# A change to a kernel

A Trainium2 kernel in raw Bass. Each change is traced through the code before it is run; then its result is given, and at the end why.

## The inputs

From the reference program:

~~~python
D_MODEL = 1024
BATCH = 1
SEQ = 256
DEPTH = 2
GRID_W = 64
CTX_LEN = 256
HEAD_DIM = 64
N_HEADS_TOTAL = D_MODEL // HEAD_DIM
A_HEADS = N_HEADS_TOTAL // 2
A_KV_HEADS = A_HEADS // 4
A_REP = A_HEADS // A_KV_HEADS
B_HEADS = N_HEADS_TOTAL // 4
C_HEADS = N_HEADS_TOTAL // 4
DIFF_DIM = HEAD_DIM // 2
WIN_H_MAX = 8
WIN_W = 16
Q_BLOCK = 128
FFN_DIM = ((8 * D_MODEL // 3 + 127) // 128) * 128
ROPE_THETA = 10000.0
EPS = 1e-6
IN_SIZES = (A_HEADS * HEAD_DIM, A_KV_HEADS * HEAD_DIM, A_KV_HEADS * HEAD_DIM,
            B_HEADS * HEAD_DIM, B_HEADS * HEAD_DIM, B_HEADS * HEAD_DIM,
            C_HEADS * HEAD_DIM, C_HEADS * HEAD_DIM, C_HEADS * HEAD_DIM)
IN_COLS = A_HEADS * HEAD_DIM + 2 * A_KV_HEADS * HEAD_DIM + 3 * B_HEADS * HEAD_DIM + 3 * C_HEADS * HEAD_DIM
N_META = 16
BLOCK = 128
N_PAD = BLOCK - N_META
FOX_HEADS = 8
FOX_HEAD_DIM = D_MODEL // 16
FOX_WIDTH = FOX_HEADS * FOX_HEAD_DIM
GLA_HEADS = 4
GLA_WIDTH = D_MODEL // 2
GLA_DK = GLA_DV // 2
def setup_inputs(seed=0):
    out = dict(first_inputs(seed))
    for name, value in second_inputs(seed + 1).items():
        if name != "x":
            out[name + "_2"] = value
    return out
def setup_inputs(seed=0):
    import zlib
    import numpy as np
    out = dict(_drawn_inputs(seed))
    spreads = {}
    factors = {'g_norm1': 8.0,
     'gq_a': 8.0,
     'gk_a': 8.0,
     'gq_b': 8.0,
     'gk_b': 8.0,
     'rpb_b': 8.0,
     'gq_c': 8.0,
     'gk_c': 8.0,
     'lambda_q1': 6.446,
     'lambda_k1': 5.477,
     'lambda_q2': 5.983,
     'lambda_k2': 3.208,
     'g_subln': 22.815,
     'g_norm2': 5.505,
     'conv_b': 5.971,
     'g_gla_out_2': 95.966,
     'g_post_ffn1_2': 24.032,
     'g_pre_ffn2_2': 22.549,
     'g_post_ffn2_2': 45.577,
     'w_alpha_up_2': 4.149,
     'b_alpha_2': 8.0,
     'b_f_2': 64.0,
     'g_pre_ffn1_2': 8.0,
     'g_pre_mix_2': 8.0,
     'g_post_mix_2': 26.657}
    for name, (base, spread) in spreads.items():
        noise = np.random.default_rng([zlib.crc32(name.encode()), seed]).standard_normal(out[name].shape)
        drawn = base * np.exp(spread * noise) if base else spread * noise
        out[name] = __import__('jax').numpy.asarray(drawn.astype(out[name].dtype))
    for name, factor in factors.items():
        out[name] = (out[name] * factor).astype(out[name].dtype)
    return out
~~~

## The kernel

This version passes the check below. Parts that the changes do not touch are left out, as marked.

~~~python
import math
from contextlib import ExitStack
import numpy as np
import concourse.bass as bass
from concourse import mybir
F32 = mybir.dt.float32
F32R = mybir.dt.float32r
I32 = mybir.dt.int32
ALU = mybir.AluOpType
ACT = mybir.ActivationFunctionType
AX = mybir.AxisListType
P = 128
D = 1024
KT = D // P
FT = 22
TX = 256
TC = 256
T1 = TX + TC
# ... lines 19 to 22 left out
RING = 4
CH = KT * P
ADA_RING = 8
AHEAD = 3
GROUP = 3
X0 = T1 - TX
X2 = X0 - NMETA
BANK = 512
NADA = 6 * KT
# ... lines 32 to 40 stand in the diff
MIX_DENSE, MIX = 41, 49
FIRST_GV, FIRST_FV, FIRST_FQK, FIRST_GR, FIRST_GATE = 5, 9, 13, 21, 25
Z_AT, DIAG_AT, EDGE_AT, LEV_AT, FOX_AT, GLA_AT, SILU_AT = 4, 6, 9, 10, 16, 18, 31
FOX_PER, FOX_END = (3, 2), (12, 20)
# ... lines 45 to 57 left out
def mix_order():
    tail = [("fox", 0), ("dense", 33), ("fox", 1), ("dense", 34), ("fox", 2), ("dense", 35), ("fox", 3), ("dense", 36),
            ("gla", 0), ("dense", 37), ("gla", 1), ("dense", 38), ("dense", 39), ("gla", 2), ("dense", 40), ("gla", 3)]
    return [("dense", i) for i in range(33)] + tail
def first_chunk(j):
    return KT * (j % 2) + j // 2
class Step:
    def __init__(self, i, k, unroll):
        self.i, self.k, self.unroll, self.j = i, k, unroll, i * unroll + k
    def over(self, base, d):
        return self.i * (self.unroll // d) + (base + self.k) // d
def steps(eng, n, unroll, peel=0, tail=0):
    turns = n // unroll
    if turns - peel < 2:
        peel = turns
    for i in range(peel):
        for k in range(unroll):
            yield Step(i, k, unroll)
    if turns > peel:
        with eng.Fori(peel, turns - tail) as i:
            for k in range(unroll):
                yield Step(i, k, unroll)
        for i in range(turns - tail, turns):
            for k in range(unroll):
                yield Step(i, k, unroll)
    for k in range(n - turns * unroll):
        yield Step(turns, k, unroll)
# ... lines 85 to 87 left out
def plan():
# ... lines 89 to 98 left out
    stages, n0, g0 = {}, 0, 0
    for name, source, n, tiles in spec:
        stages[name] = Stage(name, source, n, tiles, n0, g0)
# ... lines 102 to 111 left out
def build_program(nc, io):
    stages, n_chunks = plan()
    row, n_rows = vector_rows()
    ctx = ExitStack()
    with ctx:
        top = [0]
        def sb(name, shape, dtype=F32, at=None):
            size = 4 * int(np.prod(shape[1:]))
            size = -(-size // 32) * 32
            if at is None:
                at = top[0]
                top[0] += size
            return nc.alloc_sbuf_tensor_at(name, [P] + list(shape[1:]), dtype, offset=base + at)
        slab_bytes = 212832
        slab = ctx.enter_context(nc.sbuf_tensor("slab", [P, slab_bytes // 4], F32))
        base = nc.sbuf_base - slab_bytes if nc.sbuf_base >= slab_bytes else 0
        xT = sb("xT", [P, KT, T1])
        h_at = top[0]
        hH = sb("hH", [P, KT, T1], F32R)
        hL = sb("hL", [P, KT, T1], F32R)
        raw = sb("raw", [P, RING, CH])
        wh = sb("wh", [P, RING, CH], F32R)
        wl = sb("wl", [P, RING, CH], F32R)
# ... lines 135 to 138 left out
        mod = sb("mod", [P, NADA, 2])
# ... lines 140 to 147 left out
        arena = top[0]
        actH = sb("actH", [P, FT, T1], F32R)
        actL = sb("actL", [P, FT, T1], F32R)
# ... lines 151 to 154 left out
        top[0] = ffn_top
# ... lines 156 to 158 left out
        top[0] = arena
        nh32 = sb("nh32", [P, KT, T1])
        top[0] = ffn_top + 4 * 2 * T1
        nsq = sb("nsq", [P, 2, T1])
        nrstd = sb("nrstd", [P, 2, T1])
# ... lines 164 to 176 stand in the diff
        qkL = nc.alloc_sbuf_tensor_at("qkL", [P, 13, T1], F32R, offset=base + top[0])
        qk = sb("qk", [P, 13, T1])
        swapH = sb("swapH", [P, T1], F32R)
# ... lines 180 to 182 left out
        csum = nc.alloc_sbuf_tensor_at("csum", [P, T1], F32, offset=base + top[0])
# ... lines 184 to 188 left out
        ada_rest = nc.alloc_sbuf_tensor_at("ada_rest", [P, 2, CH], F32, offset=base + top[0])
        ada_raw = nc.alloc_sbuf_tensor_at("ada_raw", [P, ADA_RING, CH], F32, offset=base + arena + 4 * KT * T1)
        assert arena + 4 * (KT * T1 + ADA_RING * CH) <= probs_at
# ... lines 192 to 194 left out
        top[0] = probs_at
# ... lines 196 to 204 left out
        top[0] = shared_top
        c_wide = sb("c_wide", [P, 2, 512])
        c_sums = sb("c_sums", [P, 2, 2 * NADA])
        fold = sb("fold", [P, 64])
        assert top[0] <= slab_bytes, top[0]
        top[0] = arena
        actH2 = sb("actH2", [P, FT, T2], F32R)
        actL2 = sb("actL2", [P, FT, T2], F32R)
# ... lines 213 to 221 left out
        top[0] = keep
        foxHL = nc.alloc_sbuf_tensor_at("foxHL", [P, 8, T2], F32R, offset=base + keep)
        qk2 = sb("qk2", [P, 12, T2])
        glaH = nc.alloc_sbuf_tensor_at("glaH", [P, 4, T2], F32R, offset=base + top[0])
        glaL = nc.alloc_sbuf_tensor_at("glaL", [P, 4, T2], F32R, offset=base + top[0] + 16 * T2)
# ... lines 227 to 232 left out
        top[0] = arena
# ... lines 234 to 241 left out
        assert arena + merged <= top[0] - 4 * T2 and top[0] <= arena + 4 * FT * T2
# ... lines 243 to 250 left out
        edge = nc.alloc_sbuf_tensor_at("edge", [P, 4, 2, P], F32, offset=base + top[0])
# ... lines 252 to 255 left out
        top[0] = fox_at
# ... lines 257 to 262 left out
        top[0] = max(mix_top, norm2_top, shared_top)
        assert top[0] <= slab_bytes, top[0]
        ps = ctx.enter_context(nc.psum_tensor("ps", [P, 8, BANK], F32))
        def sem(name):
            return ctx.enter_context(nc.semaphore(name))
        raw_loaded = [sem(f"raw_loaded{s}") for s in range(RING)]
        ada_loaded = [sem(f"ada_loaded{s}") for s in range(ADA_RING)]
        ada_rest_loaded = [sem(f"ada_rest_loaded{s}") for s in range(2)]
        weights_loaded = [sem(f"weights_loaded{slot}") for slot in range(2)]
# ... lines 272 to 278 stand in the diff
        ada_row_ready = sem("ada_row_ready")
        ada_turned = sem("ada_turned")
        h_split = sem("h_split")
# ... lines 282 to 348 left out
        actH_ready = sem("actH_ready")
# ... lines 350 to 414 left out
        before = None
# ... lines 416 to 493 left out
        def head_tiles(l):
            tq = T1 if l == 0 else TX
# ... lines 496 to 514 left out
        S = stages
# ... lines 516 to 526 left out
        def _(sp):
            sp.dma_start(rows_in[:], io["rows"].rearrange("(g p) c -> p g c", p=P)).then_inc(rows_loaded, 16)
            for j in range(ADA_FIRST):
                if j >= ADA_RING:
                    sp.wait_ge(ada_used, j - ADA_RING + 1)
                if j == RAW_AT:
                    for c in range(EARLY):
                        sp.wait_ge(l_split, c + 1)
                        sp.dma_start(raw[:, c, :], io["w_qk"][0, KT + c]).then_inc(raw_loaded[c], 16)
                sp.dma_start(ada_raw[:, j % ADA_RING, :], io["w_ada"][0, first_chunk(j)]).then_inc(ada_loaded[j % ADA_RING], 16)
            for st in stages.values():
                w = io[st.source[0]][st.source[1]]
                first = st.source[2] if len(st.source) > 2 else 0
                down = st.name.startswith("down")
                for s in steps(sp, st.n, 12 if down else RING):
                    if st.n0 == 0 and s.j < EARLY:
                        continue
                    slot = (st.n0 + s.k) % RING
                    sp.wait_ge(l_split, st.n0 + s.j + 1)
                    if down:
                        part = s.k % 3
# ... lines 548 to 552 left out
                    sp.dma_start(raw[:, slot, 0:size], src).then_inc(raw_loaded[slot], 16)
# ... lines 554 to 559 left out
        def _(pool):
            pool.dma_start(ident[:], io["ident"]).then_inc(tables_loaded, 16)
            for half in range(2):
                ks = slice(KT // 2 * half, KT // 2 * (half + 1))
                for dst, name in ((xT[:, ks, X0:T1], "xT"), (xT[:, ks, 0:TC], "ctxT")):
                    pool.dma_start(dst, io[name].rearrange("(k p) t -> p k t", p=P)[:, ks]).then_inc(x_loaded[half], 16)
            for l in range(2):
# ... lines 567 to 571 left out
                def attention_tables():
                    pool.dma_start(band[:], io["band"]).then_inc(attn_tables, 16)
                    for qt in range(2):
                        for r in range(2):
                            first = 3 - (2 * qt + r)
                            pool.dma_start(bias_b[64 * r:64 * r + 64, qt].rearrange("p h (k c) -> p h k c", c=64),
                                           io["rpb"][l, :, :, first:first + 4, :]).then_inc(attn_tables, 16)
# ... lines 579 to 582 left out
                pool.dma_start(blocks[:], io["blocks"]).then_inc(head_tables, 16)
                pool.dma_start(rope[:], io["rope"]).then_inc(head_tables, 16)
                if l == 0:
                    for j in range(ADA_FIRST, NADA):
                        if j >= ADA_FIRST + 2:
                            pool.wait_ge(ada_used, j - 1)
                        pool.dma_start(ada_rest[:, j % 2, :], io["w_ada"][0, j]).then_inc(ada_rest_loaded[j % 2], 16)
# ... lines 590 to 601 left out
                                                  ALU.mult)
                    last.then_inc(pair_scaled, 1)
                if l == 0:
# ... lines 605 to 631 stand in the diff
                pool.wait_ge(y_ready, y_tiles[f"down1_{l}"] + 8)
                for dst, name in ((mask[:, T2 - P:T2], "causal"), (lmask[:], "lmask"), (wal[32:48], "wal%d" % l)):
                    src = io["w_alpha"][l].rearrange("r (t c) -> r t c", c=P) if name.startswith("wal") else io[name]
# ... lines 635 to 644 left out
        def _(pe):
# ... lines 646 to 649 left out
            def tile_w(slot, t):
                return wh[:, slot, t * P:(t + 1) * P], wl[:, slot, t * P:(t + 1) * P]
            def first_group(st, high, low, base, src=(hH, hL), lo=0, T=T2, ks=range(KT)):
                tiles = [((st.n0 + c) % RING, (st.g0 + c) % 4) for c in range(GROUP)]
                for c, (slot, bank) in enumerate(tiles):
                    pe.wait_ge(l_split, RING + st.n0 + c + 1)
                    pe.wait_ge(bank_free[bank], (st.g0 + c) // 4 + 1)
                for k in ks:
                    pe.wait_ge(high, base + k + 1)
                    for slot, bank in tiles:
                        w_h, w_l = tile_w(slot, k)
                        pe.matmul(ps[:, bank, lo:T], w_h, src[0][:, k, lo:T], start=k == 0, stop=False)
                        pe.matmul(ps[:, bank, lo:T], w_l, src[0][:, k, lo:T], start=False, stop=False)
                    pe.wait_ge(low, base + k + 1)
                    for slot, bank in tiles:
                        last = pe.matmul(ps[:, bank, lo:T], tile_w(slot, k)[0], src[1][:, k, lo:T], start=False, stop=k == KT - 1)
                        if k == KT - 1:
                            last.then_inc(chunk_used, 1)
            def feature_major(st, T, src=(hH, hL), peel=0, after=None, skip=0, mid=None, lo=0):
                for s in steps(pe, st.n, RING, peel=max(peel, skip > 0)):
                    if isinstance(s.j, int) and s.j < skip:
                        continue
                    slot, bank = (st.n0 + s.k) % RING, (st.g0 + s.k) % 4
                    pe.wait_ge(l_split, RING + st.n0 + s.j + 1)
                    pe.wait_ge(bank_free[bank], s.over(st.g0, 4) + 1)
                    for k in range(KT):
                        last = product(ps[:, bank, lo:T], *tile_w(slot, k), src[0][:, k, lo:T], src[1][:, k, lo:T],
                                       k == 0, k == KT - 1)
                        if mid and isinstance(s.j, int) and s.j == skip and k == 5:
# ... lines 679 to 682 left out
            def token_major(st, tiles, hook):
                for i, (j, w) in enumerate(groups(st)):
                    slot, banks = (st.n0 + j) % RING, [(st.g0 + j + i) % 4 for i in range(w)]
# ... lines 686 to 688 left out
                    for t, t0 in enumerate(tiles):
                        out = ps[:, banks[t // 2 if w == 2 else 0], (t % (4 // w)) * w * P:(t % (4 // w) + 1) * w * P]
                        for k in range(KT):
                            b_h, b_l = wh[:, slot:slot + w, k * P:(k + 1) * P], wl[:, slot:slot + w, k * P:(k + 1) * P]
# ... lines 693 to 696 left out
            def ada_chunk(bank, t, chunk, pad):
                for k in range(KT):
                    j = 32 * (k % 4)
                    last = pe.matmul(ps[j:j + 32, bank, t * P:(t + 1) * P], pad[:, k, :], chunk[:, k * P:(k + 1) * P],
                                     start=k < 4, stop=k >= 4)
                last.then_inc(ada_used, 1)
            def turn_rows(bank, g, rows):
                for t in range(4):
                    last = pe.matmul(ps[:, bank, bass.ds(g * 8 + 2 * t, 2)], rows[:, t * P:(t + 1) * P], ada_sel[:],
                                     start=True, stop=True)
                last.then_inc(ada_turned, 1)
            def widen(s):
# ... lines 709 to 711 left out
                for v in range(2):
                    for j in range(4):
                        last = pe.transpose(ps[:, 4 + 2 * v, j * P:(j + 1) * P], c_turn[:, v, j, :], ident[:])
                    last.then_inc(c_turned, 1)
            def fold_sums():
                pe.wait_ge(fold_ready, 1)
                pe.wait_ge(c_summed, 2 * NADA)
                for g in range(2):
                    last = pe.matmul(ps[64 * g:64 * g + 64, 7, 0:2 * NADA], fold[:], c_sums[:, g, :], start=True, stop=True)
                last.then_inc(ada_turned, 1)
            def down(st, T, src, p0, lo=0):
                for s in steps(pe, st.n, 12):
                    slot, bank, part = (st.n0 + s.k) % RING, (st.g0 + s.k // 3) % 4, s.k % 3
                    pe.wait_ge(l_split, RING + st.n0 + s.j + 1)
                    if part == 0:
                        pe.wait_ge(bank_free[bank], s.i + (st.g0 + s.k // 3) // 4 + 1)
                    for k in range(DOWN_PARTS[part]):
                        kk = 8 * part + k
                        if s.k < 3 and (kk == 0 or kk >= FT - 2):
                            pe.wait_ge(actL_ready, p0 + (FT - 2 if kk == 0 else kk + 1))
                        last = product(ps[:, bank, lo:T], *tile_w(slot, k), src[0][:, kk, lo:T], src[1][:, kk, lo:T],
                                       kk == 0, kk == FT - 1)
# ... lines 734 to 744 left out
            def pair_attention(l):
# ... lines 746 to 785 left out
                n, tq = len(run), T1 if l == 0 else TX
# ... lines 787 to 818 left out
            for l in range(2):
                tq = T1 if l == 0 else TX
# ... lines 821 to 823 left out
                else:
                    pe.wait_ge(silu_c_ready, 1)
                    for j in range(ADA_FIRST):
                        g, slot = j // 4, j % ADA_RING
                        if j % 4 == 0 and g >= 2:
                            pe.wait_ge(ada_row_ready, g - 1)
                        pe.wait_ge(ada_loaded[slot], 16 * (j // ADA_RING + 1))
# ... lines 831 to 885 left out
                for i in range(GROUP, N_HEADT):
                    st, s, bank, (_, _, _, _, T) = head_chunk(l, i)
                    slot = (st.n0 + s.j) % RING
# ... lines 889 to 921 left out
            def mix(l):
                st, n = S[f"mix_{l}"], norms["pre_mix", l]
                def dense(ci):
                    kind, di = ORDER[ci]
                    slot = (st.n0 + ci) % RING
# ... lines 927 to 1093 left out
            for l in range(2):
                def ffn(which):
                    n = norms[f"pre_ffn{which}", l]
                    up, dn = f"up{which}_{l}", f"down{which}_{l}"
# ... lines 1098 to 1111 left out
        def _(act):
# ... lines 1113 to 1117 left out
            def split(st, s, ahead=AHEAD):
                base = st.n0 + ahead
                if isinstance(s.j, int) and base + s.j >= n_chunks:
                    return
                slot = (base + s.k) % RING
                act.wait_ge(raw_loaded[slot], s.over(base, RING) * 16 + 16)
                act.wait_ge(chunk_used, base + s.j + 1)
                act.activation(wh[:, slot, :], raw[:, slot, :], ACT.Copy).then_inc(h_split, 1)
# ... lines 1126 to 1131 left out
            def modulated(n):
                base = 8 * split_before[n.idx]
                for k in range(KT):
                    act.wait_ge(t_ready, base + k + 1)
# ... lines 1136 to 1144 left out
            def gained(n, k):
                act.activation(hH[:, k, n.lo:T2], xs(k, n.lo), ACT.Copy, scale=col(n.which, n.layer, k)).then_inc(hh_ready, 1)
# ... lines 1147 to 1164 left out
            def pair_attention(l):
                tq = T1 if l == 0 else TX
                csq = rtmp[:, 0].rearrange("p a t -> p (a t)")[:, 0:tq]
                crs = rtmp[:, 1].rearrange("p a t -> p (a t)")[:, 0:tq]
                def copy_even(st):
# ... lines 1170 to 1172 left out
                    act.activation(probsT[:, st.g % 2, 0, 0:st.nk], ps[:, 4, 0:st.nk], ACT.Copy).then_inc(even_copied, 1)
                def round_pair(st):
                    act.wait_ge(pair_pv, st.g + 1)
                    act.activation(hH[:, st.p, 0:tq], ps[:, st.bank, 0:tq], ACT.Copy).then_inc(pair_h, 1)
                def squares(st):
# ... lines 1178 to 1181 left out
                    act.activation(csq, ps[:, st.bank, 0:tq], ACT.Square).then_inc(diff_sq, 1)
# ... lines 1183 to 1185 left out
                for i in range(n + 7):
                    if 3 <= i < n + 3:
                        copy_even(run[i - 3])
                    if 7 <= i < n + 7 and run[i - 7].last and run[i - 7].diff:
                        st = run[i - 7]
                        act.wait_ge(diff_ms, 2 * l + st.idx + 1)
                        act.activation(crs, ps[:, st.bank, 0:tq], ACT.Ln, bias=eps_col[:]).then_inc(diff_ln, 1)
# ... lines 1193 to 1203 left out
                    if 8 <= i and i - 8 < n and run[i - 8].last and run[i - 8].diff:
                        st = run[i - 8]
                        act.wait_ge(diff_n, 2 * l + st.idx + 1)
                        act.activation(hH[:, st.p, 0:tq], csum[:, 0:tq], ACT.Copy).then_inc(diff_h, 1)
            def silus(st, p0, lo):
                def round_act(s, back, j):
                    act.wait_ge(act32_ready, p0 + j + 1)
                    act.activation(actH2[:, bass.ds(j, 1), lo:].rearrange("p a t -> p (a t)"), act32b[:, back % 2, lo:],
                                   ACT.Copy).then_inc(actH_ready, 1)
                for s in steps(act, st.n, RING, peel=1):
# ... lines 1214 to 1216 left out
                    pair = s.over(0, 2)
                    if s.k % 2 == 0:
                        act.wait_ge(bank_free[bank], s.over(st.g0, 4) + 2)
# ... lines 1220 to 1223 left out
            def values_to_sbuf(st, dst, tiles, after):
                for which, (j, w) in enumerate(groups(st)):
# ... lines 1226 to 1228 left out
                    for i in range(w):
                        bank, t0, tn = (st.g0 + j + i) % 4, i * 2, min(4 // w, tiles - i * 2)
                        act.activation(dst[:, t0:t0 + tn, j * P:(j + w) * P],
                                       ps[:, bank, 0:tn * w * P].rearrange("p (t c) -> p t c", c=w * P),
                                       ACT.Copy).then_inc(bank_free[bank], 1)
                    after(which)
            def mix(l):
# ... lines 1236 to 1241 left out
                def merged(j):
                    for t in (2 * j, 2 * j + 1):
                        act.wait_ge(merge_y, 8 * l + t + 1)
                        act.activation(actH2[:, t, lo:], y2[:, t, lo:], ACT.Copy).then_inc(merge_h, 1)
                for ci in range(MIX):
# ... lines 1247 to 1264 left out
                    if 0 <= i < 8:
# ... lines 1266 to 1268 left out
                        act.activation(dst[:, 1:3, j * P:(j + 1) * P],
                                       ps[:, 2 + i % 2, P:3 * P].rearrange("p (t c) -> p t c", c=P),
                                       ACT.Copy).then_inc(vt_copied, 1)
# ... lines 1272 to 1330 left out
                    if u:
                        act.wait_ge(fox_max, u.g + 1)
                        for c in range(2):
                            w = sp[0:u.m, u.i % 3, c, 0:u.nk]
                            last = act.activation(w, w, ACT.Exp, bias=hmax[0:u.m, u.i % 2, c:c + 1], scale=-1.0,
                                                  accum_out=hsum[0:u.m, u.i % 4, c:c + 1])
                        last.then_inc(fox_exp, 1)
                    p, rest = divmod(ci - FOX_AT - 3 - FOX_PER[l], FOX_PER[l])
                    if 0 <= p < 4 and rest == 0:
                        act.wait_ge(fox_pv, 12 * l + FOX_PER[l] * (p + 1))
                        act.activation(foxHL[:, p, lo:], ps[:, 6, lo:T2], ACT.Copy).then_inc(fox_h, 1)
# ... lines 1342 to 1344 left out
                    if ci == SILU_AT + 2:
                        act.wait_ge(gla_m, l + 1)
                        act.wait_ge(fox_pv, FOX_END[l])
                        act.activation(glaH[:, :, lo:], gsb[:, :, lo:], ACT.Copy).then_inc(gla_h, 1)
# ... lines 1349 to 1351 left out
            act.activation(silu_first[:, :, 0:2], silu_c[:], ACT.Copy).then_inc(silu_c_ready, 1)
            for l in range(2):
# ... lines 1354 to 1365 left out
                tq = T1 if l == 0 else TX
# ... lines 1367 to 1378 left out
                def head_high(i):
# ... lines 1380 to 1383 left out
                    act.activation(qkH[:, t, 0:T], qk[:, t, 0:T], ACT.Copy).then_inc(qk_high, 1)
# ... lines 1385 to 1392 left out
                for i in range(N_HEADT):
# ... lines 1394 to 1398 left out
                    if i == 2:
                        act.activation(qk[:, t, 0:T], ps[:, bank, 0:T], ACT.Copy).then_inc(bank_free[bank], 1)
# ... lines 1401 to 1408 left out
                    act.activation(qk[:, t, 0:T], ps[:, bank, 0:T], ACT.Copy).then_inc(bank_free[bank], 1)
                    for t in SUMS.get(i, ())[i == 3:]:
                        head_root(t)
                    for t in TURNS.get(i, ()):
# ... lines 1413 to 1425 stand in the diff
                    if s.j:
                        act.wait_ge(*after_tile(S[f"out{l}"], s.j - 1))
                        square(n, s.j - 1)
                    if l == 0 and s.j == 0:
# ... lines 1430 to 1437 stand in the diff
                modulated(n)
                st = S[f"up{l}"]
                p0 = pair0[f"up{l}"]
                def round_act(back, j):
# ... lines 1442 to 1448 stand in the diff
                    wait_tile(st, s)
                    if part == 0 and not (isinstance(pair, int) and pair < 2):
                        act.wait_ge(act32_ready, p0 + pair - 1)
                    tap, b = row["conv_w", l] + 44 + FT * part, row["conv_b", l] + FT * part
                    act.activation(conv[:, r, part, 0:tq], ps[:, bank, 0:tq], ACT.Identity,
                                   bias=cols[:, bass.ds(pair + b, 1)],
                                   scale=cols[:, bass.ds(pair + tap, 1)]).then_inc(conv_mid, 1)
                    if part == 1:
                        if not (isinstance(pair, int) and pair == 0):
# ... lines 1458 to 1465 stand in the diff
                if l == 1:
                    act.wait_ge(meta_loaded, 16)
                for s in steps(act, 24, 12, peel=2):
                    split(st, s)
                    if s.k % 3 == 2:
                        t = s.j // 3
                        act.wait_ge(*after_tile(st, t))
                        if l:
# ... lines 1474 to 1481 stand in the diff
            for l in range(2):
                def ffn(which):
                    up, dn = f"up{which}_{l}", f"down{which}_{l}"
                    lo = norms[f"pre_ffn{which}", l].lo
                    silus(S[up], pair0[up], lo)
                    act.preload_act_table_set("natural_log_exp_and_others")
                    st = S[dn]
                    for s in steps(act, st.n, 12, peel=2 * (st.n0 + st.n == n_chunks)):
                        split(st, s)
                        if s.k % 3 == 2:
                            bank = (st.g0 + s.k // 3) % 4
                            wait_tile(st, s)
                            tile = bass.ds(s.over(0, 3), 1)
                            act.activation(nsq2[:, tile, lo:].rearrange("p a t -> p (a t)"), ps[:, bank, lo:T2],
                                           ACT.Square, scale=D ** -0.5).then_inc(sq_ready, 1)
                            act.activation(y2[:, tile, lo:].rearrange("p a t -> p (a t)"), ps[:, bank, lo:T2], ACT.Copy,
# ... lines 1498 to 1502 left out
                def one(buf, first=0):
                    return lambda s: buf[:, bass.ds(s.j + first, 1), lo:].rearrange("p a t -> p (a t)")
# ... lines 1505 to 1509 left out
                for s in steps(act, st.n, RING):
# ... lines 1511 to 1514 left out
                    act.activation(one(y2)(s), ps[:, bank, lo:T2], ACT.Copy,
                                   scale=gains2[:, l, 1, bass.ds(s.j, 1)]).then_inc(bank_free[bank], 1)
# ... lines 1517 to 1525 left out
        def _(dve):
# ... lines 1527 to 1531 left out
            def split(st, s, ahead=AHEAD):
                base = st.n0 + ahead
                if isinstance(s.j, int) and base + s.j >= n_chunks:
                    return
                slot = (base + s.k) % RING
                dve.wait_ge(h_split, base + s.j + 1)
# ... lines 1538 to 1586 left out
            def last_norm(p):
                dve.wait_ge(root_ready, p.idx + 1)
                rstd = p.rstd.unsqueeze(1).to_broadcast([P, 2, TX])
# ... lines 1590 to 1609 left out
            def shifted(n, k):
                base = 8 * split_before[n.idx]
                dve.wait_ge(t_ready, base + k + 1)
                dve.wait_ge(hh_ready, base + k + 1)
# ... lines 1614 to 1618 left out
            def norm(n, before_scale=None):
                if before_scale:
                    before_scale()
                dve.wait_ge(root_ready, n.idx + 1)
                for k in range(KT + 1):
                    if k < KT:
# ... lines 1625 to 1634 stand in the diff
                    bank = (st.g0 + (s.k // 3 if per == 3 else s.k)) % 4
                    wait_tile(st, s)
                    segs = ((0, TX, 0, X0), (TX, TC, 1, 0)) if T == T1 else ((0, TX, 0, X0),)
                    for t0, tn, c, x0 in segs:
                        x = xT[:, bass.ds(t, 1), x0:x0 + tn].rearrange("p a t -> p (a t)")
                        g = mod[:, bass.ds(t + gate, 1), c:c + 1].rearrange("p a c -> p (a c)")
                        last = dve.scalar_tensor_tensor(x, ps[:, bank, t0:t0 + tn], g, x, ALU.mult, ALU.add)
                    last.then_inc(bank_free[bank], 1)
                    then(t)
                dve.drain()
                dve.sem_inc(x_ready, 8)
# ... lines 1646 to 1649 left out
            def pair_attention(l):
                tq = T1 if l == 0 else TX
                crs = rtmp[:, 1].rearrange("p a t -> p (a t)")[:, 0:tq]
                run = pair_steps(l)
                n = len(run)
                for i in range(n + 7):
                    if 9 <= i and i - 9 < n and run[i - 9].last and run[i - 9].diff:
                        st = run[i - 9]
                        dve.wait_ge(diff_h, 2 * l + st.idx + 1)
                        dve.tensor_tensor(hL[:, st.p, 0:tq], csum[:, 0:tq], hH[:, st.p, 0:tq].bitcast(F32),
# ... lines 1660 to 1672 left out
                    if 5 <= i < n + 5 and run[i - 5].last and not run[i - 5].diff:
                        st = run[i - 5]
                        dve.wait_ge(pair_h, 6 * l + st.idx - 1)
                        dve.tensor_tensor(hL[:, st.p, 0:tq], ps[:, st.bank, 0:tq], hH[:, st.p, 0:tq].bitcast(F32),
                                          ALU.subtract).then_inc(pair_l, 1)
                    if 8 <= i and i - 8 < n and run[i - 8].last and run[i - 8].diff:
                        st = run[i - 8]
                        dve.wait_ge(diff_rs, 2 * l + st.idx + 1)
                        dve.scalar_tensor_tensor(csum[:, 0:tq], csum[:, 0:tq], qgain[:, l, 6:7], crs, ALU.mult,
                                                 ALU.mult).then_inc(diff_n, 1)
            def mix(l):
# ... lines 1684 to 1706 left out
                def decays(lev):
                    b = 1 << lev
                    dve.wait_ge(xlev_ready, 8 * l + lev + 1)
                    for c0, n in spans(lev):
                        lo, up = halves(cb[:], c0, n, b)
# ... lines 1712 to 1874 left out
            def last_rest(t):
# ... lines 1876 to 1908 left out
            for l in range(2):
                def modulation(t0, t1, groups):
                    dve.wait_ge(ada_turned, ADA_GROUPS + 1 if l else groups)
                    products = ps[:, 7, 2 * t0:2 * t1].rearrange("p (t c) -> p t c", c=2)
# ... lines 1913 to 1931 left out
                def first_modulation(g):
                    dve.wait_ge(ada_turned, g + 1)
                    pair, r, gain = slice(2 * g, 2 * g + 2), row["b_ada", 0], row["g_norm1", 0] + 2 * g
# ... lines 1935 to 1985 left out
                for i in range(N_HEADT):
# ... lines 1987 to 1998 left out
                    if i == N_HEADT - 1:
                        dve.wait_ge(attn_tables, 16 * 5 * (l + 1))
                        for qt in range(2):
                            v = bias_b[:, qt]
                            last = dve.tensor_tensor(v, v, band[:].unsqueeze(1).to_broadcast([P, 4, TX]), ALU.min)
# ... lines 2004 to 2021 left out
                if l == 0:
                    modulation(ADA_FIRST, NADA, ADA_GROUPS)
                pair_attention(l)
                if l == 0:
                    for v in range(2):
                        tiles_of = silu_c[:].rearrange("p (s j) c -> p c j s", s=2)[:, v]
                        last = dve.tensor_copy(c_turn[:, v].rearrange("p j (s f) -> p j s f", s=2),
                                               tiles_of.unsqueeze(3).to_broadcast([P, 4, 2, 64]))
                    last.then_inc(c_turn_ready, 1)
                    dve.tensor_reduce(fold[:], ident[:].rearrange("p (s f) -> p f s", s=2), AX.X, ALU.add).then_inc(fold_ready, 1)
                tq = T1 if l == 0 else TX
                def in_out(t):
                    if t >= 2:
                        add_square(norms["n2", l])
# ... lines 2036 to 2042 stand in the diff
                segs = tq // TX
                def rest_act(back, j):
                    dve.wait_ge(actH_ready, p0 + j + 1)
# ... lines 2046 to 2052 stand in the diff
                    g = 2 * p0 + s.j
                    dve.wait_ge(conv_mid, g + 1)
                    w0 = row["conv_w", l] + FT * part
                    y = conv[:, r, part, 0:tq].rearrange("p (s t) -> p s t", s=segs)
                    v = ps[:, bank, 0:tq].rearrange("p (s t) -> p s t", s=segs)
                    dve.scalar_tensor_tensor(y[:, :, 1:TX], v[:, :, 0:TX - 1], cols[:, bass.ds(pair + w0, 1)],
                                             y[:, :, 1:TX], ALU.mult, ALU.add).then_inc(conv_tap, 1)
                    dve.wait_ge(conv_tap, g + 1)
# ... lines 2061 to 2076 stand in the diff
            for l in range(2):
                for i, (name, f) in enumerate((("g_post_ffn1_2", 0.5), ("g_post_mix_2", 1.0), ("g_post_ffn2_2", 0.5))):
                    r = row[name, l]
                    last = dve.tensor_scalar(gains2[:, l, i, :], cols[:, r:r + KT], f, None, ALU.mult)
            link(last)
            dve.wait_ge(root_ready, norms["pre_ffn1", 0].idx + 1)
            for l in range(2):
                def ffn(which):
                    st = S[f"up{which}_{l}"]
                    p0 = pair0[st.name]
                    rstd, lo = norms[f"pre_ffn{which}", l].rstd, norms[f"pre_ffn{which}", l].lo
                    def rest_act(back, j):
                        dve.wait_ge(actH_ready, p0 + j + 1)
                        one = (slice(None), bass.ds(j, 1), slice(lo, T2))
# ... lines 2091 to 2093 left out
                    for s in steps(dve, st.n, RING, peel=1):
                        if not presplit(st, s, st):
                            split(st, s)
                        pair = s.over(0, 2)
# ... lines 2098 to 2103 left out
                        if not (isinstance(pair, int) and pair < 2):
                            dve.wait_ge(actL_ready, p0 + pair - 1)
                        dve.tensor_tensor(act32b[:, r, lo:], ps[:, bank, lo:T2], rstd,
                                          ALU.mult).then_inc(bank_free[bank], 1)
                        if not (isinstance(pair, int) and pair == 0):
                            rest_act(s.k // 2 + 1, pair - 1)
                        dve.wait_ge(bank_free[bank], s.over(st.g0, 4) + 2)
                        dve.wait_ge(silu_ready, p0 + pair + 1)
                        dve.tensor_tensor(act32b[:, r, lo:], act32b[:, r, lo:], silu2[:, r, lo:], ALU.mult).then_inc(act32_ready, 1)
                    rest_act(FT - 1, FT - 1)
                    for s in steps(dve, 24, 12, peel=2):
                        if s.j == 23:
                            add_square(norms[f"post_ffn{which}", l])
                        split(S[f"down{which}_{l}"], s)
# ... lines 2118 to 2212 left out
    for which in (1, 2):
# ... lines 2214 to 2216 left out
def kernel(**inputs):
# ... lines 2218 to 2221 left out
    arrays, io = {}, {}
    for name, a in {**laid_out(given), **constant_tables()}.items():
        a = np.ascontiguousarray(a)
        arrays[f"in_{name}"] = a
        io[name] = nc.dram_tensor(f"in_{name}", a.shape, mybir.dt.from_np(a.dtype), kind="ExternalInput").ap()
    io["out"] = nc.dram_tensor("out_x", (D, TX), F32, kind="ExternalOutput").ap()
# ... lines 2228 to 2230 left out
~~~

## The check

Each version is built for the chip and then run in the instruction-level simulator with its race detector on. The run must end, and the outputs must be finite and agree with the reference within bounds. A version can fail by a data race, a semaphore race, a deadlock, NaN or inf, wrong values, a read of memory that it has not written, or a refusal by the build. The simulator fills memory that was never written with NaN and refuses most reads of bytes that still belong to an earlier tile.

## Change 1, to the kernel above

~~~diff
--- before.py
+++ after.py
@@ -32,9 +32,8 @@
 ADA_FIRST = 2 * KT
 EARLY = 3
 RAW_AT = 8
-SUM_OUT, SUM_UP = 3, 18
-SUM_EARLY = SUM_OUT + 3 * SUM_UP // 2 + 1
-SUM_DOWN = [j for j in range(24) if j % 3 < 2 or j == 2]
+SUM_OUT, SUM_UP = (2, 3, 5, 6), 20
+SUM_EARLY = len(SUM_OUT) + SUM_UP
 DOWN_PARTS = (8, 8, 6)
 TILES2 = ((0, 16), (16, 128), (144, 128))
 GLA_LEVELS = 7
@@ -164,13 +163,13 @@
         assert top[0] <= first_top
         top[0] = arena
         c_turn = sb("c_turn", [P, 2, 4, P])
-        top[0] = arena + 4 * T1 * SUM_UP
+        top[0] = arena + 4 * T1 * (FT - 2)
+        products_a = sb("products_a", [P, 2, 512])
+        top[0] = arena + 4 * T1 * (2 * FT - 4)
         weights_a = sb("weights_a", [P, 2, CH])
-        top[0] = arena + 4 * T1 * (FT + SUM_UP)
-        products_a = sb("products_a", [P, 2, 2, 512])
         assert top[0] == ffn_top
         weights_b = nc.alloc_sbuf_tensor_at("weights_b", [P, 2, CH], F32, offset=base + h_at)
-        products_b = nc.alloc_sbuf_tensor_at("products_b", [P, 2, 2, 512], F32, offset=base + h_at + 8 * CH)
+        products_b = nc.alloc_sbuf_tensor_at("products_b", [P, 2, 512], F32, offset=base + h_at + 8 * CH)
         top[0] = arena
         rows_in = sb("rows_in", [P, n_rows // P, P])
         top[0] = arena
@@ -272,7 +271,6 @@
         c_turn_ready = sem("c_turn_ready")
         c_turned = sem("c_turned")
         c_wide_ready = sem("c_wide_ready")
-        c_product = sem("c_product")
         c_summed = sem("c_summed")
         fold_ready = sem("fold_ready")
         ada_used = sem("ada_used")
@@ -605,27 +603,13 @@
                     pool.wait_ge(pair_pv, PAIR_STEPS[0])
                     for j in range(2):
                         pool.dma_start(weights_a[:, j, :], io["w_ada"][1, j]).then_inc(weights_loaded[j], 16)
-                    pool.wait_ge(c_wide_ready, 2)
-                    for j in range(NADA):
-                        weights, products = (weights_a, products_a) if j < SUM_EARLY else (weights_b, products_b)
-                        pool.wait_ge(weights_loaded[j % 2], 16 * (j // 2 + 1))
-                        for v in range(2):
-                            if j:
-                                pool.wait_ge(c_summed, 2 * (j - 1) + v + 1)
-                            pool.tensor_tensor(products[:, v], weights[:, j % 2, :].rearrange("p (g k) -> p g k", g=2),
-                                               c_wide[:, v].unsqueeze(1).to_broadcast([P, 2, 512]),
-                                               ALU.mult).then_inc(c_product, 1)
-                        loads = range(j + 2, j + 3)
-                        if j + 2 in (SUM_EARLY, SUM_EARLY + 1) or j + 2 >= NADA:
-                            loads = ()
-                        if j + 1 == SUM_EARLY:
-                            up, loads = stages["up0"], range(j + 1, j + 3)
+                    for j in range(2, NADA):
+                        weights = weights_a if j < SUM_EARLY else weights_b
+                        if j == SUM_EARLY:
+                            up = stages["up0"]
                             pool.wait_ge(chunk_used, RING + up.n0 + up.n)
-                        if loads:
-                            pool.wait_ge(c_product, 2 * j + 2)
-                        for i in loads:
-                            pool.dma_start(weights[:, i % 2, :] if i < SUM_EARLY else weights_b[:, i % 2, :],
-                                           io["w_ada"][1, i]).then_inc(weights_loaded[i % 2], 16)
+                        pool.wait_ge(c_summed, 2 * (j - 1))
+                        pool.dma_start(weights[:, j % 2, :], io["w_ada"][1, j]).then_inc(weights_loaded[j % 2], 16)
             pool.wait_ge(h_ready, 24)
             pool.dma_start(xT[:, :, X2:X0], io["metaT"].rearrange("(k p) t -> p k t", p=P)).then_inc(meta_loaded, 16)
             for l in range(2):
@@ -1413,13 +1397,6 @@
                         head_high(t)
                 values_to_sbuf(S[f"v{l}"], v_tok, 4, after_values)
                 pair_attention(l)
-                def sum_products(c, products):
-                    for v in range(2):
-                        act.wait_ge(c_product, 2 * c + v + 1)
-                        for g in range(2):
-                            last = act.activation(products[:, v, g, :], products[:, v, g, :], ACT.Copy,
-                                                  accum_out=c_sums[:, g, bass.ds(2 * c + v, 1)])
-                        last.then_inc(c_summed, 1)
                 n = norms["n2", l]
                 for s in steps(act, 8, RING, peel=2):
                     split(S[f"out{l}"], s)
@@ -1430,8 +1407,6 @@
                         for v in range(2):
                             act.wait_ge(c_turned, v + 1)
                             act.activation(c_wide[:, v, :], ps[:, 4 + 2 * v, :], ACT.Copy).then_inc(c_wide_ready, 1)
-                    if l == 0 and s.j in (2, 4, 6):
-                        sum_products(s.j // 2 - 1, products_a)
                 act.wait_ge(*after_tile(S[f"out{l}"], KT - 1))
                 square(n, KT - 1)
                 root(n)
@@ -1442,7 +1417,7 @@
                     act.wait_ge(act32_ready, p0 + j + 1)
                     act.activation(actH[:, bass.ds(j, 1), 0:tq].rearrange("p a t -> p (a t)"), act32[:, back % 2, 0:tq],
                                    ACT.Copy).then_inc(actH_ready, 1)
-                for s in steps(act, st.n, RING, peel=1, tail=2 * (1 - l)):
+                for s in steps(act, st.n, RING, peel=1):
                     bank, r, part = (st.g0 + s.k) % 4, (s.k // 2) % 2, s.k % 2
                     pair = s.over(0, 2)
                     split(st, s)
@@ -1458,8 +1433,6 @@
                             round_act(s.k // 2 + 1, pair - 1)
                         act.wait_ge(conv_done, p0 + pair + 1)
                         act.activation(conv[:, r, 1, 0:tq], conv[:, r, 1, 0:tq], ACT.Silu).then_inc(silu_ready, 1)
-                    if l == 0 and not (isinstance(s.j, int) and s.j >= 2 * SUM_UP) and (s.k or isinstance(s.i, int)):
-                        sum_products(s.i * 3 + (s.k + SUM_OUT), products_a)
                 round_act(FT - 1, FT - 1)
                 st = S[f"down{l}"]
                 act.preload_act_table_set("natural_log_exp_and_others")
@@ -1474,8 +1447,6 @@
                             gained(norms["pre_ffn1", 0], t)
                         else:
                             square(norms["n1", 1], t)
-                    if l == 0 and s.j in SUM_DOWN:
-                        sum_products(SUM_EARLY + SUM_DOWN.index(s.j), products_b)
             split(S["up1_0"], Step(0, 0, RING))
             split(S["up1_0"], Step(0, 1, RING))
             root(norms["pre_ffn1", 0])
@@ -1625,10 +1596,21 @@
                         scaled(n, k)
                     if k >= 1:
                         shifted(n, k - 1)
-            def add_gated(st, l, gate, T, unroll, then):
+            def sum_chunk(c, loads, slot, vectors, weights, products):
+                dve.wait_ge(weights_loaded[slot], 16 * loads)
+                for v in vectors:
+                    if not (isinstance(c, int) and c == 0 and v == 0):
+                        dve.wait_ge(c_summed, 2 * c + v)
+                    for g in range(2):
+                        last = dve.scalar_tensor_tensor(products[:, g, :], weights[:, slot, 512 * g:512 * g + 512], 1.0,
+                                                        c_wide[:, v, :], ALU.mult, ALU.mult, accum_out=c_sums[:, g, bass.ds(2 * c + v, 1)])
+                    last.then_inc(c_summed, 1)
+            def add_gated(st, l, gate, T, unroll, then, between=None):
                 per = unroll // 4 if unroll == 12 else 1
                 for s in steps(dve, st.n, unroll, peel=2):
                     split(st, s)
+                    if between:
+                        between(s.j)
                     if per == 3 and s.k % 3 != 2:
                         continue
                     t = s.over(0, 3) if per == 3 else s.j
@@ -2036,7 +2018,15 @@
                 def in_down(t):
                     if t >= 2:
                         add_square(norms["n1", 1])
-                add_gated(S[f"out{l}"], l, 16, tq, RING, then=in_out)
+                def sum_in_out(j):
+                    if j in SUM_OUT:
+                        c = SUM_OUT.index(j)
+                        dve.wait_ge(c_wide_ready, 2)
+                        sum_chunk(c, c // 2 + 1, c % 2, (0, 1), weights_a, products_a)
+                def sum_in_down(j):
+                    c = SUM_EARLY + j
+                    sum_chunk(c, c // 2 + 1, c % 2, (0, 1), weights_b, products_b)
+                add_gated(S[f"out{l}"], l, 16, tq, RING, then=in_out, between=None if l else sum_in_out)
                 norm(norms["n2", l])
                 st = S[f"up{l}"]
                 p0 = pair0[f"up{l}"]
@@ -2046,7 +2036,7 @@
                     one = (slice(None), bass.ds(j, 1), slice(0, tq))
                     dve.tensor_tensor(actL[one].rearrange("p a t -> p (a t)"), act32[:, back % 2, 0:tq],
                                       actH[one].rearrange("p a t -> p (a t)").bitcast(F32), ALU.subtract).then_inc(actL_ready, 1)
-                for s in steps(dve, st.n, RING, peel=1):
+                for s in steps(dve, st.n, RING, peel=1, tail=1 - l):
                     bank, r, part = (st.g0 + s.k) % 4, (s.k // 2) % 2, s.k % 2
                     pair = s.over(0, 2)
                     split(st, s)
@@ -2061,16 +2051,23 @@
                     ins = dve.scalar_tensor_tensor(y[:, :, 0:TX - 1], v[:, :, 1:TX], cols[:, bass.ds(pair + w0 + 88, 1)],
                                                    y[:, :, 0:TX - 1], ALU.mult, ALU.add)
                     ins.then_inc(bank_free[bank], 1)
+                    summing = l == 0 and not (isinstance(pair, int) and pair >= SUM_UP)
+                    chunk = s.over(2 * len(SUM_OUT), 2)
+                    loads = s.over(2 * len(SUM_OUT), 4) + 1
+                    if part == 0 and summing:
+                        sum_chunk(chunk, loads, s.k // 2, (0,), weights_a, products_a)
                     if part == 1:
                         dve.drain()
                         dve.sem_inc(conv_done, 1)
                         if not (isinstance(pair, int) and pair == 0):
                             rest_act(s.k // 2 + 1, pair - 1)
+                        if summing:
+                            sum_chunk(chunk, loads, s.k // 2, (1,), weights_a, products_a)
                         dve.wait_ge(silu_ready, p0 + pair + 1)
                         dve.tensor_tensor(act32[:, r, 0:tq], conv[:, r, 0, 0:tq], conv[:, r, 1, 0:tq],
                                           ALU.mult).then_inc(act32_ready, 1)
                 rest_act(FT - 1, FT - 1)
-                add_gated(S[f"down{l}"], l, 40, tq, 12, then=last_rest if l else in_down)
+                add_gated(S[f"down{l}"], l, 40, tq, 12, then=last_rest if l else in_down, between=None if l else sum_in_down)
             rest(norms["pre_ffn1", 0], KT - 1)
             split(S["up1_0"], Step(0, 0, RING))
             split(S["up1_0"], Step(0, 1, RING))
~~~

### Trace

1. The hunks in order.
 - Constants: `SUM_OUT` becomes (2,3,5,6), `SUM_UP` 20, `SUM_EARLY` 24; `SUM_DOWN` goes.
 - Allocation: `products_a` and `products_b` shrink to [P,2,512]; `products_a` moves to arena tile 20, `weights_a` to tile 40 (a tile is 4*T1 = 2048 bytes).
 - Semaphore `c_product` removed.
 - Pool: the multiplies are removed, only the `w_ada[1]` loads stay.
 - ACT: `sum_products` and its three call sites removed; the up loop loses its tail.
 - DVE: `sum_chunk` added; `add_gated` gets `between`; sums are placed in out0, up0 and down0; the up loop gets `tail=1 - l`.

2. Counts. Out gives 4 chunks (0..3), up gives 20 (4..23), down gives 24 (24..47), total 48 = NADA. Each chunk increments `c_summed` once per vector, so 96 in all. The PE waits `c_summed, 2 * NADA` = 96. The counts meet.

3. Space. `products_a` is 2*512*4 = 4096 bytes, tiles 20..21 (actH[20], actH[21]). `weights_a` is 2*1024*4 = 8192 bytes, tiles 40..43 (actL[18..21]), ending at tile 44. The old layout also ended at 22+18+4 = 44, so `assert top[0] == ffn_top` holds. `products_b` starts at h_at + 8192 and ends at 12288, inside hH's 16384.

4. Loop indices in up0. n = 44, unroll 4, so 11 turns: i=0 static, Fori(1,10), i=10 static.
 - i=0: chunk = (8+k)//2 = 4,4,5,5; loads = 0+(8+k)//4+1 = 3; slot k//2 = 0,1. Chunk 4 is the third load of slot 0. Correct.
 - i=5: chunk 14 or 15, loads 8; slot 0 holds 0,2,..,14, and 14 is the eighth load. Correct.
 - i=9: chunks 22 and 23, loads 12. Correct.
 - i=10: pair is the int 20 or 21, so `summing` is false. Without the tail, a register pair would have passed that test; the tail closes this.
 ACT no longer tests a chunk bound, so its loop needs no tail.

5. Out and down. out0 has n=8, unroll 4: two turns, `turns - peel < 2`, all static, so `j in SUM_OUT` sees ints. c=0,1,2,3 with loads 1,1,2,2 and slots 0,1,0,1. down0 has n=24, unroll 12, also static: j=0 gives chunk 24, loads 13, slot 0; j=23 gives chunk 47, loads 24, slot 1. `between(s.j)` stands before the `continue`, so all 24 run.

6. Can a load overwrite a slot still being read? Pool waits `c_summed, 2 * (j - 1)`. For j=2 the value 2 means chunk 0 is summed for both vectors; for j=23 the value 44 means chunks 0..21. The increment sits on the g=1 instruction, after g=0 on the same engine. VectorE is strict FIFO in the Trainium skill's PSUM page, and the semaphore is attached to the engine instruction. Each `weights_loaded` semaphore has one load in flight, because the previous load was awaited before its sum. Closed.

7. Same-engine hazards on `products`. v=1 overwrites what v=0 wrote. `dve.wait_ge(c_summed, 2 * c + v)` orders them: chunk 4 v=0 waits 8, v=1 waits 9. Only chunk 0 v=0 skips, with nothing before it. g=0 and g=1 write separate halves and separate `c_sums` rows. The VectorE page warns that DRAIN does not make a same-engine read safe; no VectorE instruction in this block reads `products` back, and the PE reads `c_sums` after the count of 96.

8. Overlay with actL. `rest_act` for pair 19 writes actL[18], in weights slot 0. Slot 0 last serves chunk 22 at pair 18. Chunk 23 v=0, at pair 19 part 0, waits `c_summed` 46, so chunk 22 is finished. actL[20] is written at pair 21, after chunk 23 finished its slot 1 read at pair 19, with pair 20's `dve.drain()` in between. Chunk 24 goes to `weights_b`, so no later load lands in actL. Closed.

9. Overlay with actH. ACT writes actH[20] in `round_act` at pair 21, after `act32_ready` reaches p0+21. That increment belongs to pair 20's last DVE multiply, after pair 20's drain and after chunk 23's sums. actH[19] is below tile 20. Closed.

10. `weights_b` and `products_b` over hH. Pool waits `chunk_used, RING + up.n0 + up.n` before chunk 24, so the PE has consumed hH for up0. DVE's first `products_b` write follows `weights_loaded[0]` at 16*13, which follows that wait. The next writes of hH come from the norm after down0: `modulated` waits `t_ready`, which DVE raises after its down loop. Closed.

11. Is `c_wide` written before DVE reads it? `sum_in_out` waits `c_wide_ready, 2`. ACT writes it at out s.j=0. Could that wait close a cycle? DVE's `split` at j=2 already needs ACT's `h_split` of s.j=2, later in ACT's order than `c_wide`. The wait adds no new dependency.

12. Cycles through Pool. Up pair p waits for chunk p+4, whose load needs only chunk p+2 summed, earlier on DVE. At down j=0 DVE waits for chunk 24, and Pool waits for all up0 chunks on the PE. DVE has already released every up0 bank and issued those splits. Pool's remaining waits name only `c_summed` values DVE reaches earlier. The ACT path `round_act`, `conv_done`, `silu_ready` does not involve `c_summed`. No cycle.

13. Operands of the new instruction: in0 [P,512] fp32 from `weights`, scalar 1.0, in1 [P,512] from `c_wide`, out [P,512], accumulator [P,1], all SBUF and starting at partition 0, so the two-input quadrant rule is not touched. The VectorE page describes an accumulator output as a main instruction plus an accumulator read. That the accumulator of a multiply/multiply form sums is not stated by the Trainium skill; it replaces the ACT sum over the same 512 products, and is taken as a sum.

14. First loads. Chunks 0 and 1 are issued after `pair_pv` reaches its last step, now into arena tiles 40..43 instead of 18..21. ACT and DVE use `csum` and `rtmp` for the diff heads. Do these lie in tiles 40..43? `csum` is allocated ahead of the `probs_at` section, after `qk` (tiles 0..12) and `swapH` (13). The sizes that fix both are in left-out lines, so this stays open. `products_a` in tiles 20..21 is written only after `c_wide_ready`, past attention.

15. Removed waits. `c_product` has no printed user left. Pool's lost `c_wide_ready` wait guarded only its multiplies and is now on DVE. ACT's `c_summed` increments are gone, leaving DVE the only source.

16. Weighing: every count, slot, overlay and wait on printed lines closes. The riskiest new access is the DMA into tiles 40..43 straight after `pair_pv`; during up0 the same tiles are closed by `dve.wait_ge(c_summed, 2 * c + v)` and pair 20's `dve.drain()`. The hidden attention layout leaves some chance of a race, and the accumulator form a smaller one. The forecast is a pass.

Verdict before the run: it passes the check (chance of passing: 80 in 100).

### Result

The version passed the check. It also gave the right result on a Trainium2 chip.

## Why change 1 passed

A near version failed with a data race:

~~~text
RaceCondition: Single-core race (core 0)
WRITE(actH_68) without proper synchronization with prior op WRITE(products_a_78) which is DVE instruction #609, but this WRITE is only synchronized with DVE instructions through #605.
[cut]
~~~

From that version to this one:

~~~diff
--- before.py
+++ after.py
@@ -164,11 +164,11 @@
         top[0] = arena
         c_turn = sb("c_turn", [P, 2, 4, P])
-        top[0] = arena + 4 * T1 * (FT - 4)
-        products_a = sb("products_a", [P, 4, 512])
+        top[0] = arena + 4 * T1 * (FT - 2)
+        products_a = sb("products_a", [P, 2, 512])
         top[0] = arena + 4 * T1 * (2 * FT - 4)
         weights_a = sb("weights_a", [P, 2, CH])
         assert top[0] == ffn_top
         weights_b = nc.alloc_sbuf_tensor_at("weights_b", [P, 2, CH], F32, offset=base + h_at)
-        products_b = nc.alloc_sbuf_tensor_at("products_b", [P, 4, 512], F32, offset=base + h_at + 8 * CH)
+        products_b = nc.alloc_sbuf_tensor_at("products_b", [P, 2, 512], F32, offset=base + h_at + 8 * CH)
         top[0] = arena
         rows_in = sb("rows_in", [P, n_rows // P, P])
@@ -609,5 +609,5 @@
                             up = stages["up0"]
                             pool.wait_ge(chunk_used, RING + up.n0 + up.n)
-                        pool.wait_ge(c_summed, j - 1)
+                        pool.wait_ge(c_summed, 2 * (j - 1))
                         pool.dma_start(weights[:, j % 2, :], io["w_ada"][1, j]).then_inc(weights_loaded[j % 2], 16)
             pool.wait_ge(h_ready, 24)
@@ -700,5 +700,5 @@
             def fold_sums():
                 pe.wait_ge(fold_ready, 1)
-                pe.wait_ge(c_summed, NADA)
+                pe.wait_ge(c_summed, 2 * NADA)
                 for g in range(2):
                     last = pe.matmul(ps[64 * g:64 * g + 64, 7, 0:2 * NADA], fold[:], c_sums[:, g, :], start=True, stop=True)
@@ -1599,11 +1599,10 @@
             def sum_chunk(c, loads, slot, vectors, weights, products):
                 dve.wait_ge(weights_loaded[slot], 16 * loads)
-                if not (isinstance(c, int) and c == 0):
-                    dve.wait_ge(c_summed, c)
                 for v in vectors:
+                    if not (isinstance(c, int) and c == 0 and v == 0):
+                        dve.wait_ge(c_summed, 2 * c + v)
                     for g in range(2):
-                        last = dve.scalar_tensor_tensor(products[:, 2 * v + g, :], weights[:, slot, 512 * g:512 * g + 512], 1.0,
+                        last = dve.scalar_tensor_tensor(products[:, g, :], weights[:, slot, 512 * g:512 * g + 512], 1.0,
                                                         c_wide[:, v, :], ALU.mult, ALU.mult, accum_out=c_sums[:, g, bass.ds(2 * c + v, 1)])
-                if v == 1:
                     last.then_inc(c_summed, 1)
             def add_gated(st, l, gate, T, unroll, then, between=None):
~~~

The delicate place is `products_a`, which lies over `actH`. Here it holds [P,2,512], 4096 bytes, so it covers `actH[20]` and `actH[21]`. DVE last writes it for chunk 23 at pair 19, before that pair's `act32_ready` increment. ACT writes `actH[20]` only at pair 21, after `act.wait_ge(act32_ready, p0 + j + 1)` with j = 20, which pair 20's multiply satisfies.

The near version held [P,4,512] from `arena + 4 * T1 * (FT - 4)`, which is tiles 18 to 21. ACT's `round_act` for `actH[18]` runs at pair 19 and waits only for pair 18's multiply. DVE's first-vector sums of chunk 23 write tiles 18 and 19 in that same pair, with nothing ordering the two. The message names `actH` against `products_a`, with DVE ordered through #605 but not #609. That this is `actH[18]` against chunk 23 is likely, since no index is printed.

Halving the buffer lets both vectors reuse it, which here is ordered by `dve.wait_ge(c_summed, 2 * c + v)` and an increment per vector. Pool's `2 * (j - 1)` and the PE's `2 * NADA` follow from that. The deciding rule, that overlaid bytes written by two engines need an ordering wait, comes from the code's layout and the message.

The trace in hindsight. The forecast was right. Step 9 decided it: `actH[20]` is first written at pair 21, after chunk 23's sums at pair 19, and `actH[19]` lies below tile 20. Steps 7 and 8 close the reuse of the halved buffer and the overlay of `weights_a` on `actL[18]` to `actL[21]`. The recounts hold: 4 + 20 + 24 = 48 chunks, 96 increments, loads 12 for chunks 22 and 23. 

Step 14 left open whether `csum` and `rtmp` reach tiles 40 to 43, because those sizes are left out; the pass shows only that no race was reported there. Step 13 took the accumulator as a sum on a guess; the right values in the simulator and on the chip settle it.

To carry over. When a scratch buffer lies over tiles that another engine fills progressively, compare its last write with the wait before the first fill of its lowest tile. When the buffer is shrunk and reused, check that increments and every waiting count are scaled together.
